# A change to a kernel

A Trainium2 kernel in raw Bass. Each change is traced through the code before it is run; then its result is given, and at the end why.

## The inputs

From the reference program:

~~~python
D_MODEL = 1024
BATCH = 1
SEQ = 256
DEPTH = 1
GRID_W = 64
CTX_LEN = 256
D_MIX = D_MODEL
HEAD_DIM = 64
RW_W = D_MIX // 4
RW_H = RW_W // HEAD_DIM
RW_DH = HEAD_DIM
RW_LW = 64
RW_LA = 64
RW_LG = 128
NA_W = D_MIX // 2
NA_H = NA_W // HEAD_DIM
NA_KR = 8
NA_KC = 16
SC_W = D_MIX - RW_W - NA_W
SC_K = 3
PEER_H = 8
PEER_NKEYS = 128
PEER_N = PEER_NKEYS * PEER_NKEYS
PEER_DQ = 256
PEER_TOPK = 16
PEER_CHUNK = 128
NORM_EPS = 1e-6
GN_EPS = 64e-5
NEG_INF = -1e30
IN_SPLITS = (RW_W, RW_W, RW_W, 2 * RW_LW, 2 * RW_LA, RW_LG, NA_W, NA_W, NA_W, SC_W, SC_W, SC_W)
D_IN = sum(IN_SPLITS)
DEPTH_2 = 4
N_MIXERS = 3
Q_BLK = 128
EPS = 1e-6
NEG = -1e30
FORCE = 1e4
NSA_HEADS = 16
NSA_DK = 64
NSA_KV = 4
NSA_REP = NSA_HEADS // NSA_KV
CMP_LEN = 32
CMP_STRIDE = 16
CMP_HID = 256
SEL_LEN = 64
SEL_TOPK = 16
WIN = 512
NSA_QW = NSA_HEADS * NSA_DK
NSA_KVW = NSA_KV * NSA_DK
NSA_IN = NSA_QW + 6 * NSA_KVW + 3 * NSA_HEADS
SB_HEADS = 16
SB_DH = D_MODEL // SB_HEADS
DIFF_HEADS = 8
D_FF = 2816
def setup_inputs(seed=0):
    out = dict(first_inputs(seed))
    for name, value in second_inputs(seed + 1).items():
        if name != "x":
            out[name + "_2"] = value
    return out
def setup_inputs(seed=0):
    import zlib
    import numpy as np
    out = dict(_drawn_inputs(seed))
    spreads = {}
    factors = {'norm1_g': 5.956,
     'norm2_g': 62.832,
     'rw_w_up': 61.401,
     'rw_a0': 64.0,
     'rw_k_k': 200.0,
     'rw_k_a': 64.0,
     'rw_lnx_g': 200.0,
     'na_rpb': 64.0,
     'diff_subln_g_2': 46.849,
     'rw_w0': 7.281,
     'rw_a_up': 3.614}
    for name, (base, spread) in spreads.items():
        noise = np.random.default_rng([zlib.crc32(name.encode()), seed]).standard_normal(out[name].shape)
        drawn = base * np.exp(spread * noise) if base else spread * noise
        out[name] = jnp.asarray(drawn.astype(out[name].dtype))
    for name, factor in factors.items():
        out[name] = (out[name] * factor).astype(out[name].dtype)
    return out
~~~

## The kernel

This version passes the check below. Parts that the changes do not touch are left out, as marked.

~~~python
from contextlib import ExitStack, contextmanager
import numpy as np
import concourse.bass as bass
from concourse import mybir
F32 = mybir.dt.float32
F32R = mybir.dt.float32r
U32 = mybir.dt.uint32
ALU = mybir.AluOpType
ACT = mybir.ActivationFunctionType
AX = mybir.AxisListType
P = 128
D = 1024
# ... lines 13 to 22 left out
BANK = 512
# ... lines 24 to 50 left out
        self.sem = sem
        self.base = 0
    def at(self, n):
        return self.base + n
# ... lines 55 to 58 left out
        self.sem = sem
# ... lines 60 to 78 left out
class Core:
    def __init__(self, nc, ctx):
        self.nc = nc
        self.ctx = ctx
# ... lines 83 to 108 left out
    def sb(self, ctx, name, shape, dtype=F32, side=None):
        self.serial += 1
        return ctx.enter_context(self.nc.sbuf_tensor(f"{name}_{self.serial}", shape, dtype, side=side))
    def keep_busy(self, pe, n, bank, cols=slice(0, T)):
        if not n:
            return
        row = self.ones_r[:, 0:1]
        out = self.ps[:, bank, cols]
        for _ in range(n):
            pe.matmul(out, self.ones_r[:],
                      bass.AP(row.tensor, row.offset, [list(row.ap[0]), [0, cols.stop - cols.start]]),
                      start=True, stop=True)
# ... lines 121 to 218 left out
    return bass.AP(ap.tensor, ap.offset, [list(x) for x in ap.ap] + [[0, n]])
# ... lines 220 to 229 left out
class Tail:
    def __init__(self, core, ctx, post, pre, order, room=None):
        self.core, self.post, self.pre, self.order = core, post, pre, order
# ... lines 233 to 249 left out
        core = self.core
# ... lines 251 to 262 left out
        core = self.core
# ... lines 264 to 271 left out
        core = self.core
# ... lines 273 to 284 left out
        core = self.core
# ... lines 286 to 306 left out
        core = self.core
# ... lines 308 to 315 left out
        core = self.core
# ... lines 317 to 321 left out
        core = self.core
# ... lines 323 to 341 left out
        core = self.core
# ... lines 343 to 351 left out
        core = self.core
# ... lines 353 to 358 left out
        core = self.core
# ... lines 360 to 377 left out
        core, n = self.core, self.core.w_taken + LEAD - 1
# ... lines 379 to 382 left out
        core, done = self.core, self.core.dve_steps.done
# ... lines 384 to 391 left out
    def warm(self, pe, n):
        core = self.core
        row = core.ones_r[:, 0:1]
        for _ in range(n):
            pe.matmul(core.y[:, 0, :], core.ones_r[:], bass.AP(row.tensor, row.offset, [list(row.ap[0]), [0, BANK]]),
                      start=True, stop=True)
    def tensor(self, pe, warm=WARM, apart=False):
        core = self.core
# ... lines 400 to 406 left out
        for t in range(TT):
            if t:
                core.keep_busy(pe, 6 if apart else 2, 3, slice(0, BANK))
# ... lines 410 to 416 left out
        core.keep_busy(pe, 2, 3, slice(0, BANK))
# ... lines 418 to 449 left out
def pre_stage(core, pre):
    with ExitStack() as ctx:
        tail = Tail(core, ctx, None, pre, ())
        splits = core.split_to(0, AHEAD)
        block = ctx.enter_context(core.nc.Block())
        @block.sync
        def _(sp):
            core.issue_w(sp, 0)
        @block.scalar
        def _(act):
            for n in splits[:LEAD]:
                core.split_hi(act, n)
            tail.scalar(act)
        @block.vector
        def _(dve):
            for n in splits[:LEAD]:
                core.split_lo(dve, n)
            tail.vector(dve)
        @block.tensor
        def _(pe):
            tail.tensor(pe)
    core.split_issued = splits.stop
    tail.passed()
FF_TURNS = (FF_STEPS - 3) // 2
MOD_SHARES = ((28, KD), (20, 2 * KD))
def ffn_stage(core, mod_part, post, pre):
# ... lines 476 to 485 left out
    cols = slice(MOD_SHARES[0][0] * part, MOD_SHARES[0][0] * part + n_cols)
    gate_chunks = slice(KD * part, KD * part + n_gates)
# ... lines 488 to 499 left out
    with ExitStack() as ctx:
# ... lines 501 to 513 left out
        tail = Tail(core, ctx, post, pre, order, room)
        block = ctx.enter_context(nc.Block())
        @block.sync
        def _(sp):
# ... lines 518 to 541 left out
            sp.wait_ge(tail.yg_made.sem, tail.yg_made.at(tail.n_post))
# ... lines 543 to 550 left out
        def _(pe):
            def up(s, i=0):
                for half, n in enumerate((gate_item(s), up_item(s))):
# ... lines 554 to 557 left out
                    for m in range(2):
# ... lines 559 to 563 left out
                        cols = slice(m * P, (m + 1) * P)
# ... lines 565 to 574 left out
            def down_half(s, t, half):
                halves = [w.rearrange("p (m k) n -> p m (k n)", m=2) for w in core.w_halves(down_item(s))]
                for m in range(2):
                    last = in_three(pe, core.y[:, 2 * t + half, :],
                                    [h[:, s % 2, m, t * P:(t + 1) * P] for h in hid],
                                    [w[:, m, half * BANK:(half + 1) * BANK] for w in halves],
# ... lines 581 to 589 left out
            def last_downs(s):
                pe.wait_ge(hidden.sem, hidden.at(s + 1))
                core.split_wait(pe, down_item(s))
                for t in range(TT):
# ... lines 594 to 600 left out
                    for half in range(2):
                        down_half(s + 1, t, half).then_inc(tail.y_ready.sem, 1)
# ... lines 603 to 619 left out
            pe.wait_ge(tail.y_ready.sem, tail.y_ready.at(2 * TT))
            pe.sem_inc(w_used, 1)
            tail.tensor(pe, WARM // 2, apart=True)
        @block.scalar
        def _(act):
# ... lines 625 to 675 left out
            tail.scalar_apart(act)
        @block.vector
        def _(dve):
# ... lines 679 to 729 left out
            tail.vector_apart(dve)
# ... lines 731 to 741 left out
    tail.passed(apart=True)
    core.split_issued = splits.stop
def projections(core, items, units, side=None, split=True, ahead=S_AHEAD, tables=(), led=0, consts=(), beside=None):
# ... lines 745 to 754 left out
        def _(sp):
            for dst, src in tables:
                sp.dma_start(dst, core.io[src]).then_inc(core.semaphore_of("tables_in").sem, 16)
            for dst, src, landed in consts:
                sp.dma_start(dst, src).then_inc(landed.sem, 16)
            if side:
                side[0](sp, items)
            else:
                core.issue_w(sp, items)
# ... lines 764 to 804 left out
        def _(act):
            copy(act, 0)
        @block.vector
        def _(dve):
            if side:
                side[1](dve)
            else:
                copy(dve, 1)
        @block.gpsimd
        def _(pool):
            if side:
                side[2](pool)
            for n in () if beside else splits:
                core.split_lo(pool, n)
    core.split_issued = splits.stop if split else core.split_issued
# ... lines 820 to 822 left out
def across(core, src, item, out, scale=1.0):
# ... lines 824 to 827 left out
def along(core, src, item, out, cols=WN):
# ... lines 829 to 834 left out
    item, halves, _, _ = across(core, src, item, None)
# ... lines 836 to 847 left out
def out_projection(core, src, ahead=S_AHEAD, post=None, pre=None, room=None):
# ... lines 849 to 854 left out
    with ExitStack() as ctx:
        tail = Tail(core, ctx, post, pre, [(t, half) for half in range(2) for t in range(TT)], room) if post is not None else None
        block = ctx.enter_context(nc.Block())
        @block.sync
        def _(sp):
# ... lines 860 to 865 stand in the diff
                for t in range(TT):
                    for k in range(KD):
                        if n == 0 and t == 0 and k % 2 == 0:
# ... lines 869 to 872 left out
                    if tail and n % 2 and t < TT - 1:
                        last.then_inc(tail.y_ready.sem, 1)
                last.then_inc(core.w_used, 1)
                if tail and n % 2:
                    pe.wait_ge(core.w_used, first + n + 1)
                    pe.sem_inc(tail.y_ready.sem, 1)
            if tail:
                tail.tensor(pe)
        @block.scalar
        def _(act):
            for k in range(0, KD, 2):
                act.activation(hi[:, k:k + 2, :], src[:, k:k + 2, :], ACT.Copy).then_inc(hi_made.sem, 1)
            for n in splits[:-1] if tail else splits:
                core.split_hi(act, n)
            if tail:
                tail.scalar(act)
        @block.vector
        def _(dve):
            for k in range(0, KD, 2):
                dve.wait_ge(hi_made.sem, hi_made.at(k // 2 + 1))
                dve.tensor_tensor(lo[:, k:k + 2, :], src[:, k:k + 2, :], hi[:, k:k + 2, :],
                                  ALU.subtract).then_inc(lo_made.sem, 1)
            if tail:
                for n in splits[:-1]:
                    core.split_lo(dve, n)
                tail.vector(dve)
        @block.gpsimd
        def _(pool):
            for n in () if tail else splits:
                core.split_lo(pool, n)
    hi_made.passed(KD // 2)
    lo_made.passed(KD // 2)
    if tail:
        tail.passed()
    core.split_issued = splits.stop
LOGITS = 2 * BANK
L_BUFS = 3
HALVES = (slice(0, DH), slice(DH, 2 * DH))
SCORES_AHEAD = 2
def attention(core, ctx, mixer, split=True):
# ... lines 913 to 921 left out
    with ExitStack() as inner:
# ... lines 923 to 926 left out
        block = inner.enter_context(nc.Block())
        @block.sync
        def _(sp):
            core.issue_w(sp, 0)
        @block.tensor
        def _(pe):
# ... lines 933 to 953 left out
            for p in range(SCORES_AHEAD):
                score(p)
                core.keep_busy(pe, mixer.fill_scores[p], 7)
            for p in range(n_pairs):
# ... lines 958 to 961 left out
                core.keep_busy(pe, mixer.fill_steps if p else mixer.fill_first, mixer.free_bank)
                turn(p)
            core.keep_busy(pe, mixer.fill_last, 0)
            value(n_pairs - 1)
            core.keep_busy(pe, mixer.fill_last, 0)
        @block.gpsimd
        def _(pool):
            for n in splits:
                core.split_lo(pool, n)
            mixer.beside(pool)
# ... lines 972 to 1038 left out
    core.split_issued = splits.stop if split else core.split_issued
# ... lines 1040 to 1052 left out
class Pairs:
# ... lines 1054 to 1066 left out
    def at(self, p):
        pair, t = p // TT, p % TT
        return pair, t, slice(t * P, (t + 1) * P), causal(t)
# ... lines 1070 to 1082 left out
class NSA(Pairs):
# ... lines 1084 to 1092 left out
    turned_width = 2 * BANK + P
    def __init__(self, core, ctx):
        self.core = core
# ... lines 1096 to 1120 left out
        core = self.core
        pair, t, _, n = self.at(p)
# ... lines 1123 to 1132 left out
        _, _, _, n = self.at(p)
# ... lines 1134 to 1140 left out
    def weigh(self, dve, p, L, sums):
        core = self.core
        pair, t, _, n = self.at(p)
# ... lines 1144 to 1146 left out
        rates = bass.AP(sums.tensor, sums.offset, [list(sums.ap[0]), [3, 2], [1, 2], [0, n]])
# ... lines 1148 to 1154 left out
        core = self.core
        _, t, _, _ = self.at(p)
# ... lines 1157 to 1164 left out
    def copies(self, act, p, pT):
        core = self.core
        _, t, _, _ = self.at(p)
        m = 2 * (t + 1) * P
        act.activation(pT[:, 0:2 * BANK].rearrange("p (a n) -> p a n", a=2)[:, :, 0:m], core.ps[:, 4:6, 0:m], ACT.Copy)
        rows = CMP_ROWS + N_CMP
        return act.activation(pT[0:rows, 2 * BANK:], core.ps[0:rows, 6 + p % 2, P:2 * P], ACT.Copy)
    def value(self, pe, p, pT):
        pair, t, _, _ = self.at(p)
# ... lines 1174 to 1176 left out
        pe.matmul(O, self.vcmp[0:rows, g, :], pT[0:rows, 2 * BANK:], start=True, stop=False)
        lasts = [None, None]
        for i, v in enumerate((self.vs, self.vw)):
            for j in range(t + 1):
                for half, part in enumerate(HALVES):
                    at = half * BANK + (i * (t + 1) + j) * P
# ... lines 1183 to 1186 left out
        pair, _, tok, _ = self.at(p)
        return act.activation(self.oT[:, pair, tok], self.out_bank(p), ACT.Copy)
class Diff(Pairs):
# ... lines 1190 to 1197 left out
        self.core = core
# ... lines 1199 to 1211 left out
    def at(self, p):
        t, h = divmod(p, DIFF_HEADS)
        return h, t, slice(t * P, (t + 1) * P), causal(t)
# ... lines 1215 to 1231 left out
        h, _, tok, n = self.at(p)
# ... lines 1233 to 1235 left out
        core = self.core
        h, t, _, n = self.at(p)
# ... lines 1238 to 1243 left out
        _, _, _, n = self.at(p)
# ... lines 1245 to 1249 left out
        core = self.core
        _, _, _, n = self.at(p)
# ... lines 1252 to 1259 left out
        core = self.core
        _, t, _, _ = self.at(p)
# ... lines 1262 to 1265 left out
        _, _, _, n = self.at(p)
        return act.activation(pT[:, 0:n], self.core.ps[:, 4 + p % 2, 0:n], ACT.Copy)
    def value(self, pe, p, pT):
        h, t, _, _ = self.at(p)
# ... lines 1270 to 1274 left out
        h, t, _, _ = self.at(p)
# ... lines 1276 to 1295 left out
        self.core = core
# ... lines 1297 to 1302 left out
        self.after = core.sb(ctx, "after", [P, P])
# ... lines 1304 to 1311 left out
        pair, _, tok, n = self.at(p)
# ... lines 1313 to 1321 left out
        _, _, _, n = self.at(p)
# ... lines 1323 to 1325 left out
        steps.done(act, act.activation(soft, soft, ACT.Exp, scale=-1.0))
        return act.activation(soft, soft, ACT.Ln, bias=1.0)
    def logits(self, dve, p, L, mx):
        core = self.core
        _, _, _, n = self.at(p)
        soft, scan = self.soft[:, p % 2, :, 0:n], self.scan[:, :, 0:n]
        L = L.rearrange("p (a n) -> p a n", a=2)
        S = self.scores_of(p, n)
# ... lines 1334 to 1341 left out
        _, _, _, n = self.at(p)
        both = L.rearrange("p (a n) -> p a n", a=2)[:, :, 0:n]
        return act.activation(both, both, ACT.Exp)
    def turn(self, pe, p, L):
        core = self.core
        _, t, _, _ = self.at(p)
# ... lines 1348 to 1354 left out
        _, _, _, n = self.at(p)
        return act.activation(pT[:, 0:2 * n], self.core.ps[:, 6, 0:2 * n], ACT.Copy)
    def value(self, pe, p, pT):
        pair, t, _, _ = self.at(p)
# ... lines 1359 to 1368 left out
        pair, _, tok, _ = self.at(p)
# ... lines 1370 to 1376 left out
        core.alibi = core.sb(ctx, "alibi", [P, NSA_HEADS, T])
# ... lines 1378 to 1409 left out
def build_blocks(dve, blk, srcT, pe_col, i, taps):
    for c in taps:
        for up in range(2):
            part = slice(up * DH, (up + 1) * DH)
# ... lines 1414 to 1418 left out
def compress(core, n, blk, w2, srcT, pe_col):
# ... lines 1420 to 1426 left out
    with ExitStack() as ctx:
        hT = flat(n.oT)[:, 0:4 * nb].rearrange("p (i m n) -> p i m n", i=2, m=2)
        block = ctx.enter_context(nc.Block())
        @block.sync
        def _(sp):
            core.issue_w(sp, 4)
        @block.vector
        def _(dve):
            build_blocks(dve, blk, srcT, pe_col, 1, range(CMP_LEN // 2)).then_inc(built.sem, 1)
            core.dve_steps.done(dve, dve.memset(n.vcmp[:], 0.0))
            for item in splits:
                core.split_lo(dve, item)
            for i in range(2):
                dve.wait_ge(outs.sem, outs.at(i + 1))
                if i == 0:
                    dve.tensor_copy(n.kcmpT[:].rearrange("p g n -> p (g n)"), core.ps[:, 4, 0:nb])
                else:
                    for half, part in enumerate(HALVES):
                        rows = slice(half * CMP_ROWS, half * CMP_ROWS + N_CMP)
                        dve.tensor_copy(n.vcmp[rows, :, part],
                                        core.ps[0:N_CMP, 5, 0:NSA_KV * DH].rearrange("p (g n) -> p g n", g=NSA_KV))
        @block.scalar
        def _(act):
            gate = n.gate[:]
            core.act_steps.done(act, act.activation(gate, gate, ACT.Sigmoid))
            for i in range(2):
                act.wait_ge(hid.sem, hid.at(i + 1))
                for m in range(2):
                    last = act.activation(hT[:, i, m, :], core.ps[:, 2 * i + m, 0:nb], ACT.Gelu_apprx_tanh)
                last.then_inc(act_h.sem, 1)
                if i == 0:
                    for item in splits:
                        core.split_hi(act, item)
        @block.tensor
        def _(pe):
            for i in range(2):
                for part in range(2):
                    item = first + 2 * i + part
                    if i == 1 and part == 0:
                        core.keep_busy(pe, 8, 7, slice(0, BANK))
# ... lines 1467 to 1492 left out
            core.keep_busy(pe, 2, 7, slice(0, BANK))
    core.split_issued = splits.stop
# ... lines 1495 to 1504 left out
        projections(core, 12, units, tables=[(n.after[:], "after")], led=LEAD)
# ... lines 1506 to 1516 left out
        core.alibi = core.sb(ctx, "alibi", [P, NSA_HEADS, T])
# ... lines 1518 to 1522 left out
        projections(core, 12, units, tables=[(core.alibi[:], "alibi")], led=LEAD,
                    consts=[(n.lam_in[:].rearrange("p n d -> p (n d)"), lam_dram.partition_broadcast(P), consts),
                            (g[:], core.io["subln_g"], consts)])
# ... lines 1526 to 1531 left out
            def _(dve):
                o4 = n.o[:].rearrange("p t (h e) -> p t h e", h=DIFF_HEADS)
                sq4 = sq[:].rearrange("p t (h e) -> p t h e", h=DIFF_HEADS)
                dve.tensor_scalar(n.ss[:], n.ss[:], 1.0 / P, EPS, ALU.mult, ALU.add).then_inc(ss.sem, 1)
                dve.tensor_scalar(g[:], g[:], n.keep, None, ALU.mult).then_inc(gained.sem, 1)
                dve.wait_ge(roots.sem, roots.at(1))
                core.dve_steps.done(dve, dve.reciprocal(n.ss[:], n.ss[:]))
                for t in range(TT):
                    dve.tensor_tensor(sq4[:, t], o4[:, t], wide(n.ss[:, t, :], P), ALU.mult).then_inc(normed.sem, 1)
            @block.scalar
            def _(act):
                act.preload_act_table_set("sqrt_and_others")
                act.wait_ge(ss.sem, ss.at(1))
                act.activation(n.ss[:], n.ss[:], ACT.Sqrt).then_inc(roots.sem, 1)
                act.wait_ge(gained.sem, gained.at(1))
                for k in range(0, KD, 2):
                    act.wait_ge(turned.sem, turned.at(k // 2 + 1))
                    act.activation(oT[:, k:k + 2, :], core.ps[:, k // 2, :].rearrange("p (k n) -> p k n", k=2),
                                   ACT.Copy, scale=g[:, 0:1])
            @block.tensor
            def _(pe):
                for t in range(TT):
                    pe.wait_ge(normed.sem, normed.at(t + 1))
                    for k in range(KD):
                        last = pe.transpose(core.ps[:, k // 2, (k % 2) * T + t * P:(k % 2) * T + (t + 1) * P],
                                            sq[:, t, k * P:(k + 1) * P], core.ident[:])
                        if t == TT - 1 and k % 2:
                            last.then_inc(turned.sem, 1)
# ... lines 1560 to 1563 left out
    turned.passed(KD // 2)
def second_block(core):
    taken = {"nsa": 0}
# ... lines 1567 to 1573 stand in the diff
        with core.nc.Block() as block:
            @block.scalar
# ... lines 1576 to 1585 stand in the diff
            ffn_stage(core, None if last else (layer + 1, 0), 0, 1)
            if kind == "nsa":
                nsa_stage(core, taken["nsa"])
# ... lines 1589 to 1623 left out
    after = np.where(np.arange(P)[None, :] < q, np.float32(0.0), np.float32(NEG))
# ... lines 1625 to 1676 left out
def backwards(ap):
    (step, n), = ap.ap[1:]
    return bass.AP(ap.tensor, ap.offset + step * (n - 1), [list(ap.ap[0]), [-step, n]])
def spread(ap, n):
    return bass.AP(ap.tensor, ap.offset, [list(ap.ap[0]), [0, n]] + [list(x) for x in ap.ap[1:]])
# ... lines 1682 to 1685 left out
TILES = 2 * TT
class RecurrenceTables:
    def __init__(self, core, ctx):
        sb = lambda name, shape: core.sb(ctx, name, shape)
# ... lines 1690 to 1708 left out
class Recurrence:
    def __init__(self, core, ctx, tables):
        sb = lambda name, shape: core.sb(ctx, name, shape)
# ... lines 1712 to 1717 left out
        self.kc = sb("rw_kc", [P, TILES, 2, RW_H, 2, DH])
        self.bx = sb("rw_bx", [P, TILES, 3, RW_H, 2, DH])
# ... lines 1720 to 1722 left out
def rw_prepare_stage(core, rw, a, room):
    nc = core.nc
    names = ("kk_sum", "kk_root", "kk_unit", "wa_up", "wa_in", "wa_out", "cums", "decays", "ends")
    s = {n: core.semaphore_of("rw_" + n) for n in names}
    with ExitStack() as ctx:
        wa = room.rearrange("p (t d n) -> p t d n", t=TILES, d=2)
# ... lines 1729 to 1731 left out
        rises = gates[:, 0:2 * TILES * RW_W].rearrange("p (t d n) -> p t d n", t=TILES, d=2)
        raw = gates[:, 2 * TILES * RW_W:].rearrange("p (t n) -> p t n", t=TILES)
        ta = rw.state[:, 1:].rearrange("p c h n -> p (c h n)").rearrange("p (t d n) -> p t d n", t=TILES, d=2)
        unit = core.sb(ctx, "kk", [P, TILES, RW_W])[:]
        st = core.sb(ctx, "kk_st", [P, TILES * RW_H])
        block = ctx.enter_context(nc.Block())
        def by_head(ap):
            return ap.rearrange("p t (h n) -> p (t h) n", h=RW_H)
        def part(d):
            return slice(d * DH, (d + 1) * DH)
        def cum_bank(t):
            return 2 * ((t + 2) % TILES)
        def both(ap):
            return bass.AP(ap.tensor, ap.offset, [list(ap.ap[0]), [0, 2]] + [list(x) for x in ap.ap[1:]])
# ... lines 1746 to 1758 left out
        def _(sp):
            core.issue_w(sp, 0)
        @block.tensor
        def _(pe):
            for t in range(TILES):
                tok = slice(t * P, (t + 1) * P)
# ... lines 1765 to 1769 left out
            for t in range(TILES):
                pe.wait_ge(s["wa_in"].sem, s["wa_in"].at(cum_bank(t) // 2 + 1))
                pe.wait_ge(s["wa_out"].sem, s["wa_out"].at(t + 1))
                for i in range(2):
                    for d in range(2):
                        last = pe.matmul(core.ps[:, cum_bank(t) + d, i * RW_W:(i + 1) * RW_W], rw.cums[:, d, i, :],
                                         wa[:, t, d, 0:RW_W], start=True, stop=True)
                last.then_inc(s["cums"].sem, 1)
            pe.wait_ge(s["decays"].sem, s["decays"].at(1))
            for t in range(TILES):
                for h in range(RW_H):
                    at = 2 * (RW_H * t + h)
                    for d in range(2):
# ... lines 1783 to 1788 stand in the diff
                act.wait_ge(s["wa_in"].sem, s["wa_in"].at(t + 1))
                act.activation(wa[:, t], wa[:, t], ACT.Sigmoid).then_inc(s["wa_out"].sem, 1)
            for t in range(TILES):
# ... lines 1792 to 1794 left out
            for t in range(TILES):
                act.wait_ge(s["cums"].sem, s["cums"].at(t + 1))
                src = core.ps[:, cum_bank(t):cum_bank(t) + 2, :]
                act.activation(fall(t), src, ACT.Exp)
                act.activation(rises[:, t], src[:, :, 0:RW_W], ACT.Exp,
                               scale=-1.0).then_inc(s["decays"].sem, 1)
            act.wait_ge(s["ends"].sem, s["ends"].at(1))
            for t in range(TILES):
                for d in range(2):
                    for c in range(2):
                        at = 2 * RW_H * t + c
                        act.activation(rw.p_end[part(d), place_of(t, c, d), :],
                                       core.ps[part(d), cum_bank(0) + d, at:at + 2 * RW_H - 1:2], ACT.Exp)
        @block.gpsimd
        def _(pool):
            pool.wait_ge(s["kk_unit"].sem, s["kk_unit"].at(1))
            for t in range(TILES):
                pool.wait_ge(s["decays"].sem, s["decays"].at(t + 1))
                pool.tensor_tensor(nat(rw.kc, t, 0), dec(t, 1), both(heads(unit[:, t, :])), ALU.mult)
                if t >= TT:
                    pool.tensor_tensor(nat(rw.bx, t, 2), dec(t, 0), both(heads(a.r[:, t - TT, :])), ALU.mult)
        @block.vector
        def _(dve):
# ... lines 1818 to 1822 left out
            for t in range(TILES):
                gate_in(t)
                if t == 0:
                    done(dve, dve.tensor_tensor(raw, a.k[:], spread(rw.rows[:, 0, :], TILES), ALU.mult))
# ... lines 1827 to 1830 left out
            for t in range(TILES):
# ... lines 1832 to 1842 left out
            for t in range(TILES):
                last = dve.tensor_tensor(ta[:, t], both(unit[:, t, :]), wa[:, t, :, RW_W:], ALU.mult)
            done(dve, last)
            for t in range(TILES):
                dve.wait_ge(s["decays"].sem, s["decays"].at(t + 1))
# ... lines 1848 to 1851 left out
    for n in ("wa_up", "wa_in", "wa_out", "cums", "decays"):
        s[n].passed(TILES)
def rw_tile_stage(core, rw, a, t, mods, room):
# ... lines 1855 to 1861 left out
    with ExitStack() as ctx:
        late = core.gates[:].rearrange("p v n -> p (v n)")[:, 0:8 * RW_W].rearrange("p (d n) -> p d n", d=2)
        chT = room[:, 0:TILES * RW_H * P].rearrange("p (i h n) -> p i h n", i=TILES, h=RW_H)
        tri = room[:, TILES * RW_H * P:].rearrange("p (d i h n) -> p d i h n", d=2, i=4, h=RW_H)
        bx, kc = rw.bx[:, t], rw.kc[:, t]
        mg = chT[:, 0:2]
        block = ctx.enter_context(nc.Block())
# ... lines 1869 to 1874 left out
        def part(d):
            return slice(d * DH, (d + 1) * DH)
        def hd(h):
            return slice(h * DH, (h + 1) * DH)
        def map_bank(d, c):
            return (4 * d + 3, RW_W) if c == d else (4 * d + 2, 0)
        tok = slice(t * P, (t + 1) * P)
# ... lines 1882 to 1890 left out
        def _(sp):
            core.issue_w(sp, TILE_ITEMS)
# ... lines 1893 to 1910 left out
        def _(dve):
            steps = core.dve_steps
            dots(dve, 5)
            for g in range(groups):
                for d in range(2):
                    dve.wait_ge(w["tri"][d].sem, w["tri"][d].at(2 * g + 2))
                    mask = rw.masks[:, d, g, :]
                    every = bass.AP(mask.tensor, mask.offset, [list(mask.ap[0]), [0, 2], [0, RW_H], list(mask.ap[1])])
# ... lines 1919 to 1954 left out
            for d in range(2):
# ... lines 1956 to 1962 left out
                if is_x:
                    x = t - TT
                    for c in range(2):
                        bank, at = map_bank(d, c)
                        ch = slice(c * CHUNK, (c + 1) * CHUNK)
# ... lines 1968 to 1976 left out
        def _(pe):
# ... lines 1978 to 1983 left out
            for g in range(groups):
                pe.wait_ge(s["turn1_out"].sem, s["turn1_out"].at(3 + g))
                for i in (2 * g, 2 * g + 1):
                    src, dst = ((1, 0), (2, 0), (1, 3), (2, 3))[i]
                    for h in range(RW_H):
                        at = (i % 2) * RW_W + h * DH
                        for d, c in ((0, 0), (1, 1), (0, 1), (1, 0)):
                            ch = slice(c * CHUNK, (c + 1) * CHUNK)
# ... lines 1992 to 1995 left out
            def by_chunk(dst, stationary, moving, done):
                for h in range(RW_H):
                    for c in range(2):
                        ch = slice(c * CHUNK, (c + 1) * CHUNK)
# ... lines 2000 to 2028 left out
            for d in range(2):
                pe.wait_ge(w["mg_out"][d].sem, w["mg_out"][d].at(1))
                if is_x:
                    for h in range(RW_H):
                        for c in range(2):
                            ch = slice(c * CHUNK, (c + 1) * CHUNK)
# ... lines 2035 to 2037 left out
                    for h in range(RW_H):
                        for c in range(2):
                            ch = slice(c * CHUNK, (c + 1) * CHUNK)
                            pe.matmul(core.ps[ch, 4 * d + 3, hd(h)], tri[ch, d, 3, h, :], a.v[ch, t, hd(h)],
                                      start=True, stop=False)
                        for c in range(2):
                            ch = slice(c * CHUNK, (c + 1) * CHUNK)
                            pe.matmul(core.ps[ch, 4 * d + 3, hd(h)], tri[ch, d, 2, h, :], mg[ch, d, h, DH:P],
                                      start=False, stop=True)
                for h in range(RW_H):
                    for c in range(2):
                        ch = slice(c * CHUNK, (c + 1) * CHUNK)
                        pe.matmul(core.ps[part(d), 4 * d + c, hd(h)], mg[ch, d, h, 0:DH], bx[ch, 0, h, d, :],
                                  start=True, stop=True)
                for h in range(RW_H):
                    for c in range(2):
                        ch = slice(c * CHUNK, (c + 1) * CHUNK)
                        dst = core.ps[part(d), 4 * d + c, RW_W + h * DH:RW_W + (h + 1) * DH]
                        pe.matmul(dst, bx[ch, 1, h, d, :], a.v[ch, t, hd(h)], start=True, stop=False)
                    for c in range(2):
                        ch = slice(c * CHUNK, (c + 1) * CHUNK)
# ... lines 2059 to 2069 left out
def rw_chain_stage(core, rw, m):
# ... lines 2071 to 2077 left out
    def part(d):
        return slice(d * DH, (d + 1) * DH)
    with nc.Block() as block:
        @block.sync
        def _(sp):
            core.issue_w(sp, 0)
            sp.wait_ge(kept_rows.sem, kept_rows.at(2))
            sp.dma_start(core.mod_rows[0:in_rest, :], m.turned[0:in_rest, 0, :]).then_inc(stored.sem, 16)
            sp.dma_start(core.mod_rows[in_rest:in_all, :], m.turned[0:in_all - in_rest, 1, :]).then_inc(stored.sem, 16)
            sp.wait_ge(stored.sem, stored.at(32))
            every = core.mod_rows.rearrange("(a c) p -> a (c p)", a=1)
            sp.dma_start(m.rows[:].rearrange("p v n -> p (v n)"),
                         every[:, 0:in_rest * P].partition_broadcast(P)).then_inc(rows_in.sem, 16)
        @block.scalar
        def _(act):
            act.wait_ge(chunks.sem, chunks.at(1))
            act.activation(m.turned[:, 0, :], core.y[0:in_rest, 0, 0:P], ACT.Copy).then_inc(kept_rows.sem, 1)
            act.activation(m.turned[0:in_all - in_rest, 1, :], core.y[0:in_all - in_rest, 0, P:2 * P],
                           ACT.Copy).then_inc(kept_rows.sem, 1)
        @block.tensor
        def _(pe):
            pe.transpose(core.y[0:in_rest, 0, 0:P], m.cols[:].rearrange("p v k -> p (v k)"), core.ident[:])
            pe.transpose(core.y[0:in_all - in_rest, 0, P:2 * P], core.gate_cols[:].rearrange("p v k -> p (v k)"),
# ... lines 2101 to 2106 stand in the diff
                                         rw.state[part(d), n, h, :], start=True, stop=True)
                    last.then_inc(moved[d].sem, 1)
            for d in range(2):
# ... lines 2110 to 2119 left out
        def _(dve):
            for n in range(NCH):
                for d in range(2):
                    new = rw.state[part(d), n + 1, :, :]
                    end = wide(rw.p_end[part(d), n, :], DH)
                    src = rw.gamma[part(d), n, :, :]
                    if n:
                        dve.wait_ge(moved[d].sem, moved[d].at(n))
                        core.dve_steps.done(dve, dve.tensor_tensor(
                            new, heads(core.ps[part(d), d, 0:RW_W]), src, ALU.add))
                        src = new
                    dve.tensor_tensor(new, src, end, ALU.mult).then_inc(kept[d].sem, 1)
            for d in range(2):
                dve.wait_ge(y_done.sem, y_done.at(d + 1))
                core.dve_steps.done(dve, dve.tensor_tensor(
                    rw.y[:], rw.y[:], core.ps[:, 2 + d, :].rearrange("p (t n) -> p t n", t=TT), ALU.add))
# ... lines 2136 to 2142 left out
def rw_output_stage(core, rw, a, outT):
# ... lines 2144 to 2149 left out
    with ExitStack() as ctx:
# ... lines 2151 to 2153 left out
        block = ctx.enter_context(nc.Block())
# ... lines 2155 to 2159 left out
        def _(act):
            act.activation(a.gT[:], a.gT[:], ACT.Sigmoid).then_inc(gate.sem, 1)
            act.wait_ge(var.sem, var.at(1))
            act.activation(st[:, 1, :], st[:, 1, :], ACT.Sqrt).then_inc(root.sem, 1)
            act.wait_ge(turned.sem, turned.at(1))
            act.activation(outT[:, 0:2, :], core.ps[:, 1, :].rearrange("p (k n) -> p k n", k=2), ACT.Copy)
        @block.tensor
        def _(pe):
            pe.wait_ge(gate.sem, gate.at(1))
            pe.wait_ge(consts.sem, consts.at(RW_CONSTS))
            for x in range(TT):
# ... lines 2171 to 2176 stand in the diff
                    last = pe.transpose(core.ps[:, 1, k * T + x * P:k * T + (x + 1) * P],
                                        rw.y[:, x, k * P:(k + 1) * P], core.ident[:])
            last.then_inc(turned.sem, 1)
# ... lines 2180 to 2213 left out
def opening_stage(core, m, cond_rows, hT, hcT, xn, xc, rows, loads):
# ... lines 2215 to 2224 left out
    with ExitStack() as ctx:
# ... lines 2226 to 2230 left out
        block = ctx.enter_context(nc.Block())
        @block.sync
        def _(sp):
            sp.dma_start(cond[:], core.io["cond1_in"]).then_inc(cond_in.sem, 16)
            sp.dma_start(core.x[:], core.io["x_in"]).then_inc(x_in.sem, 16)
            sp.dma_start(core.ident[:], core.io["ident"]).then_inc(ident_in.sem, 16)
            core.issue_a(sp, 2)
            sp.dma_start(xc, core.io["ctx_in"]).then_inc(ctx_in.sem, 16)
            core.issue_a(sp, 2)
            sp.dma_start(g[:], core.io["norm1_g"]).then_inc(consts.sem, 16)
            sp.dma_start(bias[:], core.io["mod_bias1"][:, 0:2 * KD]).then_inc(consts.sem, 16)
            sp.dma_start(core.cond[:], core.io["cond2_in"]).then_inc(rows_in.sem, 16)
            core.issue_a(sp, MOD1_FIRST - A_SLOTS)
            for row, name in zip(cond_rows, ("cond1_row", "cond2_row")):
                sp.dma_start(row[:], core.io[name].partition_broadcast(P)).then_inc(rows_in.sem, 16)
            core.issue_w(sp, 0)
            loads(sp)
        @block.scalar
        def _(act):
# ... lines 2250 to 2259 left out
            act.activation(rows[:, 0:2 * BANK].rearrange("p (c n) -> p c n", c=2), core.ps[0:2, 0:2, :],
# ... lines 2261 to 2270 left out
        def _(dve):
            dve.memset(core.eps[:], EPS)
            steps.done(dve, dve.memset(core.ones[:], 1.0))
# ... lines 2274 to 2289 left out
            dve.tensor_copy(rows[:, 2 * BANK:].rearrange("p (c n) -> p c n", c=2),
# ... lines 2291 to 2305 left out
        def _(pe):
# ... lines 2307 to 2317 left out
            for k in range(KD):
                pe.wait_ge(core.a_loaded[k % A_SLOTS], (k // A_SLOTS + 1) * 16)
                for c in range(M_COLS // BANK):
                    last = pe.matmul(core.ps[0:2, c, :], cond[:, k, :],
                                     core.a_ring[:, k % A_SLOTS, c * BANK:(c + 1) * BANK],
# ... lines 2323 to 2333 left out
    core.retire(x_in=16, ctx_in=16, ident_in=16, cond_in=16, mod1_consts=32, cond_rows_in=48, cond_made=1,
                open_means=2, open_roots=2, open_scaled=2 * TT, open_turned=KD, open_kept=KD // 2,
                open_rows_out=2, open_cols_in=1, open_shaped=1)
# ... lines 2337 to 2367 left out
    projections(core, PROJ1, units, side, split=False)
# ... lines 2369 to 2374 left out
        self.core, self.a, self.outT = core, a, outT
# ... lines 2376 to 2396 left out
        pair, _, tok, _ = self.at(p)
# ... lines 2398 to 2400 left out
        pair, t, _, _ = self.at(p)
# ... lines 2402 to 2417 left out
        both = L.rearrange("p (a n) -> p a n", a=2)
        return dve.tensor_tensor(both, both, wide(sums[:, 0:2], 2 * T), ALU.mult)
    def turn(self, pe, p, L):
        core = self.core
# ... lines 2422 to 2429 left out
        pair, _, _, _ = self.at(p)
# ... lines 2431 to 2440 left out
        pair, _, tok, _ = self.at(p)
        return act.activation(self.outT[:, 2 + pair, tok], self.out_bank(p), ACT.Copy)
def mask_neighbours(core, pool, bias, loaded):
    pool.wait_ge(loaded.sem, loaded.at(16))
    for half in range(P // GRID):
        part = slice(half * GRID, (half + 1) * GRID)
# ... lines 2447 to 2457 left out
        attention(core, ctx, Neighbours(core, ctx, a, outT), split=False)
def recurrent_mixer(core, m, a, tables, outT, mods):
    nc = core.nc
    consts = core.semaphore_of("rw_consts")
    with ExitStack() as ctx:
        rw = Recurrence(core, ctx, tables)
        m.turned = core.sb(ctx, "mod_turned", [4 * KD, 2, P])
        with nc.Block() as block:
            @block.sync
            def _(sp):
                sp.wait_ge(consts.sem, consts.at(RW_CONSTS))
            @block.scalar
            def _(act):
                act.activation(a.waT[:, 0, :], a.waT[:, 0, :], ACT.Tanh)
# ... lines 2472 to 2477 stand in the diff
            rw_tile_stage(core, rw, a, t, mods, room)
        rw_chain_stage(core, rw, m)
        rw_output_stage(core, rw, a, outT)
    core.retire(rw_consts=RW_CONSTS)
def mixed_stage(core, m):
# ... lines 2483 to 2485 left out
    with ExitStack() as ctx:
        t_sb = core.sb(ctx, "gated", [P, TT, D])
        ss = core.sb(ctx, "ss1", [P, TT])
        block = ctx.enter_context(nc.Block())
        x = core.x
        @block.vector
        def _(dve):
            do = lambda ins: core.dve_steps.done(dve, ins)
            dve.wait_ge(rows_in.sem, rows_in.at(16))
            for i in range(2 * TT):
                t, part = i // 2, slice((i % 2) * BANK, (i % 2 + 1) * BANK)
# ... lines 2497 to 2510 left out
        def _(act):
            act.wait_ge(mean.sem, mean.at(1))
            act.activation(ss[:], ss[:], ACT.Sqrt).then_inc(root.sem, 1)
            for k in range(0, KD, 2):
                act.wait_ge(turned.sem, turned.at(k // 2 + 1))
                act.activation(core.hT[:, k:k + 2, :], core.ps[:, k // 2, :].rearrange("p (k n) -> p k n", k=2),
                               ACT.Copy)
        @block.tensor
        def _(pe):
            pe.wait_ge(rows.sem, rows.at(TT))
            for k in range(KD):
                for t in range(TT):
                    last = pe.transpose(core.ps[:, k // 2, (k % 2) * T + t * P:(k % 2) * T + (t + 1) * P],
                                        core.h2[:, t, k * P:(k + 1) * P], core.ident[:])
                if k % 2:
                    last.then_inc(turned.sem, 1)
# ... lines 2527 to 2552 left out
def peer_stage(core, m):
# ... lines 2554 to 2565 left out
    with ExitStack() as ctx:
# ... lines 2567 to 2588 left out
        block = ctx.enter_context(nc.Block())
# ... lines 2590 to 2599 left out
        def _(sp):
            sp.dma_start(keys[:], core.io["peer_keys"]).then_inc(keys_in.sem, 16)
            sp.dma_start(count[:], core.io["count16"]).then_inc(keys_in.sem, 16)
            sp.dma_start(core.final_g[:], core.io["final_g"].partition_broadcast(P)).then_inc(final_in.sem, 16)
            core.issue_w(sp, PEER_H - W_SLOTS)
            for slot in range(G_SLOTS):
                sp.wait_ge(landed[slot].sem, landed[slot].at(16 * uses(slot)))
            core.issue_w(sp, W_SLOTS)
            sp.wait_ge(dve_freed.sem, dve_freed.at(rows_of_dve(EXPERTS)))
            sp.wait_ge(pe_freed.sem, pe_freed.at(rows_of_pe(EXPERTS)))
            gates_at = core.mod_rows.rearrange("(a c) p -> a (c p)", a=1)[:, 4 * D:]
            sp.dma_start(core.gates[:].rearrange("p v n -> p (v n)"),
                         gates_at.partition_broadcast(P)).then_inc(core.gates_in.sem, 16)
        @block.gpsimd
        def _(pool):
            for n in range(EXPERTS):
                slot = n % G_SLOTS
                if n % UNIT == 0:
                    pool.wait_ge(listed.sem, listed.at(n // UNIT + 1))
                if n >= G_SLOTS:
                    before = n - G_SLOTS
                    if before % DVE_EVERY:
                        pool.wait_ge(pe_freed.sem, pe_freed.at(rows_of_pe(before + 1)))
                    else:
                        pool.wait_ge(dve_freed.sem, dve_freed.at(rows_of_dve(before + 1)))
                at = n % UNIT
                pool.indirect_dma_start(rows(slot), None, core.io["experts"],
                                        bass.IndirectOffsetOnAxis(ap=idx[:, n // UNIT, at:at + 1], axis=0)).then_inc(
                                            landed[slot].sem, 16)
        @block.tensor
        def _(pe):
# ... lines 2631 to 2655 left out
            for b in range(BATCHES):
                for n in range(PER_BATCH * b, PER_BATCH * (b + 1)):
# ... lines 2658 to 2661 left out
                    for half in range(2):
                        last = pe.matmul(core.y[:, 2 * t + half, :], diag[:, b % G_BATCHES, n % PER_BATCH, :],
                                         rows(n % G_SLOTS)[:, D + half * BANK:D + (half + 1) * BANK],
# ... lines 2665 to 2704 left out
        def _(dve):
            def choose(h):
# ... lines 2707 to 2710 left out
                def top16(values, out, out_i, n):
                    for half in range(2):
                        cols = slice(8 * half, 8 * half + 8)
# ... lines 2714 to 2806 left out
            def finish(t, batches):
                dve.wait_ge(pe_freed.sem, pe_freed.at(rows_of_pe(PER_BATCH * batches)))
                dve.wait_ge(dve_freed.sem, dve_freed.at(rows_of_dve(PER_BATCH * batches)))
                for half in range(2):
                    part = slice(half * BANK, (half + 1) * BANK)
# ... lines 2812 to 2854 left out
        self.core, self.m = core, m
        self.last_item = core.w_taken + RW_ITEMS
    def finish(self, dve):
        core, m, cols = self.core, self.m, self.cols
# ... lines 2859 to 2872 left out
        core.hT = core.sb(ctx, "hT", [P, KD, T])
# ... lines 2874 to 2926 left out
        core.h2 = core.sb(ctx, "h2", [P, TT, D])
        core.final_g = core.sb(ctx, "final_g", [P, D])
# ... lines 2929 to 2953 left out
        before = (s > t) if d else (s < t)
        cums[:, d, 0] = ((before | (s == t)) & same) * np.float32(LOG_DECAY)
        cums[:, d, 1] = (before & same) * np.float32(LOG_DECAY)
        before = (row > col) if d else (row < col)
# ... lines 2958 to 2993 left out
        block = ctx.enter_context(nc.Block())
        @block.sync
        def _(sp):
            core.issue_w(sp, 0)
        @block.scalar
        def _(act):
            act.wait_ge(mean.sem, mean.at(1))
            act.activation(ss[:], ss[:], ACT.Sqrt).then_inc(root.sem, 1)
        @block.vector
        def _(dve):
            for t in range(TT):
                core.dve_steps.done(dve, dve.tensor_tensor_reduce(
                    junk[:, t, :], core.x[:, t, :], core.x[:, t, :], 1.0, 0.0, ALU.mult, ALU.add, ss[:, t:t + 1]))
            dve.tensor_scalar(ss[:], ss[:], 1.0 / D, EPS, ALU.mult, ALU.add).then_inc(mean.sem, 1)
            dve.wait_ge(root.sem, root.at(1))
            core.dve_steps.done(dve, dve.reciprocal(ss[:], ss[:]))
            dve.wait_ge(loaded.sem, loaded.at(16))
            for t in range(TT):
                dve.scalar_tensor_tensor(out=core.x[:, t, :], in0=core.x[:, t, :], scalar=ss[:, t:t + 1],
                                         in1=g[:], op0=ALU.mult, op1=ALU.mult)
# ... lines 3014 to 3020 left out
        def _(sp):
            sp.dma_start(out.rearrange("a (t p) d -> p (a t) d", p=P), core.x[:]).then_inc(stored.sem, 16)
            sp.wait_ge(stored.sem, 16)
def build_program(nc, io, out, mod_rows):
    with ExitStack() as ctx:
        core = Core(nc, ctx)
        core.mod_rows = mod_rows
        core.gates_in = core.semaphore_of("gates_in")
        core.io = io
        core.w_stream, core.a_stream = io["w_stream"], io["a_stream"]
        core.m_stream, core.t_stream = io["m_stream"], io["t_stream"]
        core.ps = ctx.enter_context(nc.psum_tensor("ps", [P, BANKS, BANK], F32))
        core.y = core.ps[:, 4:8, :]
        core.ring = core.sb(ctx, "w_ring", [P, W_SLOTS, ITEM])
        core.x = core.sb(ctx, "x", [P, TT, D])
# ... lines 3036 to 3041 stand in the diff
        core.gate_cols = core.sb(ctx, "gate_cols", [P, 3, KD])
        core.norm_pre = core.sb(ctx, "norm_pre", [P, DEPTH, 3, KD])
        core.norm_post = core.sb(ctx, "norm_post", [P, 3, KD])
        core.gates = core.sb(ctx, "gates", [P, 3, D])
# ... lines 3046 to 3066 left out
~~~

## The check

Each version is built for the chip and then run in the instruction-level simulator with its race detector on. The run must end, and the outputs must be finite and agree with the reference within bounds. A version can fail by a data race, a semaphore race, a deadlock, NaN or inf, wrong values, a read of memory that it has not written, or a refusal by the build. The simulator fills memory that was never written with NaN and refuses most reads of bytes that still belong to an earlier tile.

## Change 1, to the kernel above

~~~diff
--- before.py
+++ after.py
@@ -860,6 +860,8 @@
             core.issue_w(sp, items)
         @block.tensor
         def _(pe):
+            if not tail:
+                core.keep_busy(pe, 16, 3, slice(0, BANK))
             for n in range(items):
                 core.split_wait(pe, first + n)
                 halves = core.w_halves(first + n)
@@ -1567,7 +1569,6 @@
     with ExitStack() as ctx:
         core.start_splits(ctx)
         core.mod_cols = core.sb(ctx, "mod_cols", [P, 6 * KD])
-        core.ones_r = core.sb(ctx, "ones_r", [P, P], F32R)
         core.cmp_bias = core.sb(ctx, "cmp_bias", [P, NSA_HEADS, TT, N_CMP])
         core.cmp_valid = core.sb(ctx, "cmp_valid", [P, TT, N_CMP])
         tables = core.semaphore_of("attention_tables")
@@ -1576,10 +1577,6 @@
             def _(act):
                 act.dma_start(core.cmp_bias[:], core.io["cmp_bias"]).then_inc(tables.sem, 16)
                 act.dma_start(core.cmp_valid[:], core.io["cmp_valid"]).then_inc(tables.sem, 16)
-            @block.vector
-            def _(dve):
-                ones = core.ones[:, 0:1]
-                dve.tensor_copy(core.ones_r[:], bass.AP(ones.tensor, ones.offset, [list(ones.ap[0]), [0, P]]))
         pre_stage(core, 0)
         for layer, kind in enumerate(MIXERS):
             last = layer == DEPTH - 1
@@ -1783,6 +1780,8 @@
                         last = pe.matmul(core.ps[part(d), cum_bank(0) + d, at:at + 2], wa[:, t, d, h * DH:(h + 1) * DH],
                                          rw.chunk_sum[:], start=True, stop=True)
             last.then_inc(s["ends"].sem, 1)
+            pe.wait_ge(s["decays"].sem, s["decays"].at(TILES))
+            core.keep_busy(pe, 14, cum_bank(1), slice(0, BANK))
         @block.scalar
         def _(act):
             def gate(t):
@@ -2101,6 +2100,7 @@
                          core.ident[:]).then_inc(chunks.sem, 1)
             for n in range(1, NCH):
                 for d in range(2):
+                    core.keep_busy(pe, 1, 7)
                     pe.wait_ge(kept[d].sem, kept[d].at(n))
                     for h in range(RW_H):
                         last = pe.matmul(core.ps[part(d), d, h * DH:(h + 1) * DH], rw.psi[part(d), n, h, :],
@@ -2171,6 +2171,7 @@
                 last = pe.matmul(core.ps[:, 0, x * RW_W:(x + 1) * RW_W], a.gT[:, x * P:(x + 1) * P], g_up[:],
                                  start=True, stop=True)
             last.then_inc(gates.sem, 1)
+            core.keep_busy(pe, 12, 2, slice(0, BANK))
             pe.wait_ge(done.sem, done.at(1))
             for k in range(2):
                 for x in range(TT):
@@ -2472,6 +2473,8 @@
             @block.vector
             def _(dve):
                 dve.memset(rw.state[:, 0, :, :], 0.0)
+                ones = core.ones[:, 0:1]
+                dve.tensor_copy(core.ones_r[:], bass.AP(ones.tensor, ones.offset, [list(ones.ap[0]), [0, P]]))
         room = m.rows[:].rearrange("p v n -> p (v n)")
         rw_prepare_stage(core, rw, a, room)
         for t in range(TILES):
@@ -3036,6 +3039,7 @@
         core.cond = core.sb(ctx, "cond2", [P, KD])
         core.ident = core.sb(ctx, "identity", [P, P])
         core.ones = core.sb(ctx, "ones", [P, 1])
+        core.ones_r = core.sb(ctx, "ones_r", [P, P], F32R)
         core.eps = core.sb(ctx, "eps", [P, 1])
         core.shift = core.sb(ctx, "shift", [P, 3, KD])
         core.gain = core.sb(ctx, "gain", [P, 3, KD])
~~~

### Trace

1. Hunks in order:
   - out_projection's PE: with no tail, 16 matmuls into bank 3, columns 0:512.
   - second_block: the `ones_r` allocation goes.
   - second_block: the DVE copy filling `ones_r` goes.
   - rw_prepare_stage's PE: a wait for `decays` at TILES, then 14 matmuls into `cum_bank(1)`.
   - rw_chain_stage's PE: one matmul into bank 7, columns 0:T, before each wait on `kept[d]`.
   - rw_output_stage's PE: 12 matmuls into bank 2.
   - recurrent_mixer: the DVE copy from `core.ones` into `core.ones_r`.
   - build_program: `ones_r`, [128, 128] F32R, allocated for the whole program.

2. Is `ones_r` written before every read? `core.ones` is filled by `dve.memset(core.ones[:], 1.0)` in opening_stage. The copy stands in recurrent_mixer's first Block, beside `dve.memset(rw.state[:, 0, :, :], 0.0)`. The prepare, tile, chain and output stages each open their own Block afterwards. Prepare's matmuls are thus the first new readers, one Block after the write. The old version had the same form: a copy in one Block, with PE reads in the Blocks following. The removed body contained no wait or increment, so no semaphore count depends on it. The remaining Block in second_block still has its scalar body with both DMAs.

3. Could an earlier first-block reader meet unfilled `ones_r`? The attribute existed only from second_block, so any first-block `keep_busy` with n above 0 would have failed on the name in the passing version. Neighbours therefore reaches `if not n: return`. The untailed out_projection needs the mixer output, of which `outT[:, 0:2, :]` comes from rw_output_stage. The copy precedes it.

4. Prepare, by numbers: TILES = 4, and `cum_bank(t) = 2 * ((t + 2) % TILES)` gives 4, 6, 0, 2. The target is bank 6, which holds the first half of tile 1's sums. ACT reads `core.ps[:, cum_bank(t):cum_bank(t) + 2, :]` in two activations per tile and increments `decays` on the second. ACT is strict FIFO, and `decays` reaching 4 follows tile 1's reads. The gate values that once filled bank 6 were consumed before cums tile 1, by `wa_in` at cum_bank(1)//2 + 1 = 4. ACT's later p_end reads are of banks 4 and 5. Pool cannot use PSUM. DVE's lines 1848 to 1851 are left out.

5. Can that wait hang? PE gives `ends` before waiting. ACT increments `decays` four times in a loop needing only `cums` 1 to 4, which PE has already issued, and only afterwards waits for `ends`. No cycle forms. The counter is monotone with one incrementing engine, and `passed(TILES)` matches 4.

6. Chain: bank 7 is `core.y` index 3. ACT reads `core.y[..., 0, ...]`, which is bank 4. DVE reads banks 0 and 1 through `core.ps[part(d), d, 0:RW_W]` and banks 2 and 3 through `core.ps[:, 2 + d, :]`. In trip n=1, d=0, PE writes bank 7 while ACT may be in bank 4: different banks. The same holds at n = NCH-1. The Trainium skill's PSUM page makes a collision a matter of bank and quadrant, so none arises. It also says `start` clears bits over the whole bank; no accumulation group is open in bank 7 there, as each chain matmul goes to bank d with start and stop both set.

7. Output stage: gates go to bank 0 and transposes to bank 1; ACT reads bank 1. Bank 2 was last read by DVE in the chain Block, before this one opened. The gate matmuls increment `gates` before the filler, so DVE may read bank 0 beside bank 2 without touching it. Lines 2180 to 2213 are not printed.

8. out_projection: the filler runs first on PE, before `split_wait`. ACT and DVE there work on `src`, `hi` and `lo` in SBUF, and Pool on splits. Even if an unseen output shared bank 3, later PE matmuls land after the filler in program order and start their own groups.

9. Operand legality: `ones_r` stays F32R and is written by the same rounding copy. The moving operand is a step-0 row of at most 512, and one output is 512 fp32, exactly one bank. The call in the chain uses T=256 columns. Each matmul starts and stops its own group.

10. Space: the first block gains 128 × 4 = 512 bytes per partition, while the second block's total is unchanged. The first-block total cannot be formed from the printed lines.

11. Weighing: no fault is established. The riskiest new access is prepare's write to bank 6, closed by `pe.wait_ge(s["decays"].sem, s["decays"].at(TILES))`. Residual doubt lies in the 512 bytes and in unprinted PSUM readers. A pass is forecast.

Verdict before the run: it passes the check (chance of passing: 88 in 100).

### Result

The version passed the check.

## Why change 1 passed

A near version failed with a data race:

~~~text
PsumBankConflict: PSUM bank conflict (core 0): PE WRITE(ps) and the earlier Activation READ(ps) both use PSUM bank 6, partitions 0-31, and nothing orders them: the earlier instruction is Activation instruction #82 and engine PE is only synchronized with Activation instructions through #80.
Prior Instruction I-1481 : ACT Activation out=[dt.float32@gates_13_set+512:[[3072, 128], [1, 512]]] in=[dt.float32@ps_set+3072:[[4096, 128], [512, 2], [1, 256]], 0, -1, 0] func=ActivationFunctionType.Exp  update:S[rw_decays]++1
[cut]
~~~

From that version to this one:

~~~diff
--- before.py
+++ after.py
@@ -1781,5 +1781,6 @@
                                          rw.chunk_sum[:], start=True, stop=True)
             last.then_inc(s["ends"].sem, 1)
-            core.keep_busy(pe, 20, cum_bank(1), slice(0, BANK))
+            pe.wait_ge(s["decays"].sem, s["decays"].at(TILES))
+            core.keep_busy(pe, 14, cum_bank(1), slice(0, BANK))
         @block.scalar
         def _(act):
~~~

The easiest place to break was the filler in rw_prepare_stage. With TILES = 4, `cum_bank(1)` is 2 * ((1 + 2) % 4) = 6, where ACT still reads tile 1's sums. Before the filler PE had waited only for `decays` at 1, which covers tile 0, whose banks 4 and 5 the `ends` matmuls reuse.

The near version kept just that wait. Its message names PE's write to bank 6 and Activation #82. That read starts at `ps_set+3072`, and 3072 / 512 = 6; it has 256 columns in each of two banks, function Exp and an update of `rw_decays`, so it fits the `rises` activation of tile 1. PE was synchronized through #80, which fits tile 0's `rises`: two activations per tile follow.

`pe.wait_ge(s["decays"].sem, s["decays"].at(TILES))` closes this. The increment sits on each tile's second activation, and the Trainium skill's PSUM page says ScalarE is strict FIFO and that an engine-attached update fires at completion. Value 4 thus follows every ACT read of the sums. The drop from 20 matmuls to 14 orders nothing. `ends` is issued before the new wait, so ACT is not blocked.

The deciding rule, from the message and that page, is that two engines' accesses to one bank and quadrant need an ordering.

On a chip. No chip run of this version is shown, and a pass in the simulator leaves that open.

The trace in hindsight. The forecast was right. Step 4 decided it: bank 6, two activations per tile, and the increment on the second. Step 5 rightly found no cycle. Step 3 inferred from the passing version that Neighbours issues no filler, and step 8 allowed for an unseen output in bank 3. Step 7 noted that part of the output stage is not printed, and step 4 did the same for DVE's last lines. The pass settles the 512 bytes of step 10 and, for the simulator, those unprinted PSUM readers.

To carry over. When filler matmuls are put into a PSUM bank that another engine still reads, work out the bank number and check that the wait before them counts up to that bank's last reader, not only to the reader of an earlier tile's bank.
